# A change to a kernel

A Trainium2 kernel in Tile. Each change is traced through the code before it is run; then its result is given, and at the end why.

## The inputs

From the reference program:

~~~python
D_MODEL = 1024
BATCH = 1
SEQ = 2048
DEPTH = 1
D_MIX = D_MODEL
SB_HEADS = 8
SB_HEAD_DIM = 64
SB_WIDTH = SB_HEADS * SB_HEAD_DIM
DF_HEADS = 4
DF_HEAD_DIM = 64
DF_V_DIM = 2 * DF_HEAD_DIM
DF_QK_WIDTH = DF_HEADS * 2 * DF_HEAD_DIM
DF_WIDTH = DF_HEADS * DF_V_DIM
IN_COLS = 4 * SB_WIDTH + 2 * DF_QK_WIDTH + 2 * DF_WIDTH
BLOCK_Q = 128
EPS = 1e-6
kernel_name = "hybrid_stickbreak_diffattn_adaln_block"
_drawn_inputs = setup_inputs
def setup_inputs(seed: int = 0) -> dict:
    key = jax.random.key(seed)
    ks = jax.random.split(key, 16)
    f32 = jnp.float32
    d = D_MODEL
    return {
        "x": jax.random.normal(ks[0], (BATCH, SEQ, d), f32),
        "c": jax.random.normal(ks[1], (BATCH, d), f32),
        "norm_g": 1.0 + 0.02 * jax.random.normal(ks[2], (DEPTH, d), f32),
        "w_ada": 0.5 * d ** -0.5 * jax.random.normal(ks[3], (DEPTH, d, 3 * d), f32),
        "b_ada": 0.01 * jax.random.normal(ks[4], (DEPTH, 3 * d), f32),
        "w_in": d ** -0.5 * jax.random.normal(ks[5], (DEPTH, d, IN_COLS), f32),
        "q_norm_g": 1.0 + 0.02 * jax.random.normal(ks[6], (DEPTH, DF_HEAD_DIM), f32),
        "k_norm_g": 1.0 + 0.02 * jax.random.normal(ks[7], (DEPTH, DF_HEAD_DIM), f32),
        "lambda_q1": 0.1 * jax.random.normal(ks[8], (DEPTH, DF_HEAD_DIM), f32),
        "lambda_k1": 0.1 * jax.random.normal(ks[9], (DEPTH, DF_HEAD_DIM), f32),
        "lambda_q2": 0.1 * jax.random.normal(ks[10], (DEPTH, DF_HEAD_DIM), f32),
        "lambda_k2": 0.1 * jax.random.normal(ks[11], (DEPTH, DF_HEAD_DIM), f32),
        "subln_g": 1.0 + 0.02 * jax.random.normal(ks[12], (DEPTH, DF_V_DIM), f32),
        "w_out": D_MIX ** -0.5 * jax.random.normal(ks[13], (DEPTH, D_MIX, d), f32),
    }
def setup_inputs(seed=0):
    import zlib
    import numpy as np
    out = dict(_drawn_inputs(seed))
    spreads = {}
    factors = {'norm_g': 6.337,
     'b_ada': 6.082,
     'q_norm_g': 8.0,
     'k_norm_g': 8.0,
     'lambda_q1': 5.718,
     'lambda_k1': 64.0,
     'lambda_q2': 64.0,
     'subln_g': 36.298,
     'lambda_k2': 8.0}
    for name, (base, spread) in spreads.items():
        noise = np.random.default_rng([zlib.crc32(name.encode()), seed]).standard_normal(out[name].shape)
        drawn = base * np.exp(spread * noise) if base else spread * noise
        out[name] = __import__('jax').numpy.asarray(drawn.astype(out[name].dtype))
    for name, factor in factors.items():
        out[name] = (out[name] * factor).astype(out[name].dtype)
    return out
~~~

## The kernel

This version passes the check below. Lines that stand in the diff are not repeated here, as marked.

~~~python
from contextlib import ExitStack
import concourse.bass as bass
import concourse.tile as tile
from concourse import mybir
from concourse._compat import with_exitstack
F32 = mybir.dt.float32
F32R = mybir.dt.float32r
BF16 = mybir.dt.bfloat16
I32 = mybir.dt.int32
AF = mybir.ActivationFunctionType
ALU = mybir.AluOpType
AX = mybir.AxisListType
PSUM = bass.MemoryType.PSUM
DRAM = bass.MemoryType.DRAM
T = 2048
D = 1024
TH = 1024
KT = 8
NSB = 8
NDF = 4
EPS = 1e-6
LAM_INIT = 0.2
OUT_SCALE = 0.8
KAPPA_CAP = 2.0 ** 100
SLOPES = [2.0 ** (-2.0 * (h + 1)) for h in range(NDF)]
# ... lines 26 to 32 stand in the diff
    hpool = ctx.enter_context(tc.tile_pool(name="hpool", bufs=1))
    wpool = ctx.enter_context(tc.tile_pool(name="wpool", bufs=3))
    ppool = ctx.enter_context(tc.tile_pool(name="ppool", bufs=2))
# ... lines 36 to 45 stand in the diff
    nc.sync.dma_start(ident, identd)
    cc = ctile([128, KT], "cc")
    nc.sync.dma_start(cc, cT)
    badat = ctile([128, 24], "badat")
    nc.sync.dma_start(badat, b_ada)
    ngt = ctile([128, KT], "ngt")
    nc.sync.dma_start(ngt, normg)
    qgt = ctile([128, 1], "qgt")
    nc.sync.dma_start(qgt, qg)
    kgt = ctile([128, 1], "kgt")
    nc.sync.dma_start(kgt, kg)
    sgt = ctile([128, 1], "sgt")
    nc.sync.dma_start(sgt, subg)
    lamt = ctile([128, 4, 64], "lamt")
    nc.sync.dma_start(lamt, lam4.unsqueeze(0).broadcast_to([128, 4, 64]))
    maskf = ctile([128, 128], "maskf")
    nc.sync.dma_start(maskf, maskd)
    dist = ctile([128, T], "dist")
    ones = ctile([128, 1], "ones")
    nc.vector.memset(ones, 1.0)
    identb = ctile([128, 128], "identb", BF16)
    nc.vector.tensor_copy(identb, ident)
    maskb = ctile([128, 128], "maskb", BF16)
    nc.vector.tensor_copy(maskb, maskf)
    qgain = ctile([128, NDF], "qgain")
    for h in range(NDF):
        nc.vector.tensor_scalar(out=qgain[:, h:h + 1], in0=qgt, scalar1=0.125 / SLOPES[h],
                                scalar2=None, op0=ALU.mult)
    subg8 = ctile([128, 1], "subg8")
    nc.vector.tensor_scalar(out=subg8, in0=sgt, scalar1=OUT_SCALE, scalar2=None, op0=ALU.mult)
    lprod = ctile([128, 2, 64], "lprod")
    nc.vector.tensor_tensor(out=lprod, in0=lamt[:, 0::2, :], in1=lamt[:, 1::2, :], op=ALU.mult)
    ldot = ctile([128, 2], "ldot")
    nc.vector.reduce_sum(out=ldot, in_=lprod, axis=AX.X)
    lexp = ctile([128, 2], "lexp")
    nc.scalar.activation(lexp, ldot, AF.Exp)
    neglam = ctile([128, 1], "neglam")
    nc.vector.tensor_tensor(out=neglam, in0=lexp[:, 1:2], in1=lexp[:, 0:1], op=ALU.subtract)
    nc.vector.tensor_scalar(out=neglam, in0=neglam, scalar1=-LAM_INIT, scalar2=None, op0=ALU.add)
    def dtile(shape, name):
        return dram.tile(shape, F32, name=name, tag=name)
    kst = [[dtile([2, 2, 64, TH], f"kst{p}_{h}") for h in range(2)] for p in range(8)]
    qst = [[dtile([2, 2, 64, TH], f"qst{p}_{h}") for h in range(2)] for p in range(8)]
    vst = [[dtile([128, 8, 128], f"vst{p}_{h}") for h in range(2)] for p in range(NSB)]
    vdt = [[dtile([128, 8, 256], f"vdt{p}_{h}") for h in range(2)] for p in range(NDF)]
    gst = [[dtile([128, TH], f"gst{p}_{h}") for h in range(2)] for p in range(8)]
    mst = [[dtile([128, TH], f"mst{p}_{h}") for h in range(2)] for p in range(8)]
    def rsqrt(v, n):
        ti = col.tile([128, n], I32, name="rs_i", tag="rs_i")
        y = col.tile([128, n], F32, name="rs_y", tag="rs_y")
        t = col.tile([128, n], F32, name="rs_t", tag="rs_t")
        nc.vector.tensor_scalar(out=ti, in0=v.bitcast(I32), scalar1=1, scalar2=None,
                                op0=ALU.logical_shift_right)
        nc.vector.tensor_scalar(out=y.bitcast(I32), in0=ti, scalar1=-1, scalar2=0x5F3759DF,
                                op0=ALU.mult, op1=ALU.add)
        for _ in range(3):
            nc.vector.tensor_tensor(out=t, in0=y, in1=y, op=ALU.mult)
            nc.vector.tensor_tensor(out=t, in0=t, in1=v, op=ALU.mult)
            nc.vector.tensor_scalar(out=t, in0=t, scalar1=-0.5, scalar2=1.5,
                                    op0=ALU.mult, op1=ALU.add)
            nc.vector.tensor_tensor(out=y, in0=y, in1=t, op=ALU.mult)
        return y
    def big(name):
        return apool.tile([128, 1024], F32, name=name, tag="big", bufs=8)
    mod = ctile([128, 24], "mod")
# ... lines 111 to 117 stand in the diff
                                 rhs=cc[:, k:k + 1], start=True, stop=True)
        s = col.tile([128, 8], F32, name="adas", tag="adas")
        nc.vector.reduce_sum(out=s, in_=ps[:, 0:64].rearrange("p (j k) -> p j k", k=8), axis=AX.X)
# ... lines 121 to 161 stand in the diff
            raw = wpool.tile([128, 1024], F32, name="raw", tag="raw", bufs=2)
            rv = raw.rearrange("p (k c) -> p k c", c=256)
            nc.sync.dma_start(rv, w[kk * 512:(kk + 1) * 512, c0:c0 + 256].rearrange(
# ... lines 165 to 171 stand in the diff
    def mm3(ps, aH, aL, bH, bL, first, last):
        nc.tensor.matmul(ps, lhsT=aH, rhs=bH, start=first, stop=False)
        nc.tensor.matmul(ps, lhsT=aH, rhs=bL, start=False, stop=False)
        nc.tensor.matmul(ps, lhsT=aL, rhs=bH, start=False, stop=last)
    def split_store(ps, dst, scale=None):
        st = ppool.tile([128, 2, 512], F32R, name="stg", tag="stg")
        if scale is None:
            nc.scalar.copy(st[:, 0], ps)
            nc.vector.tensor_tensor(out=st[:, 1], in0=ps, in1=st[:, 0].bitcast(F32),
                                    op=ALU.subtract)
        else:
            nc.scalar.activation(st[:, 0], ps, AF.Copy, scale=scale)
            nc.vector.scalar_tensor_tensor(out=st[:, 1], in0=ps, scalar=scale,
                                           in1=st[:, 0].bitcast(F32), op0=ALU.mult,
                                           op1=ALU.subtract)
        for i in range(2):
            nc.sync.dma_start(dst[i], st[:, i].bitcast(F32))
    def proj_T(h, half, c0, evac):
        hH, hL = h
# ... lines 191 to 202 stand in the diff
        def f(ps, c, half, ch):
            p = (c - base) // 128
            t = dst[p][half]
            split_store(ps, [t[:, i, :, ch * 512:ch * 512 + 512] for i in range(2)])
        return f
    def ev_gate(ps, c, half, ch):
        st = ppool.tile([128, 2, 512], F32, name="stg", tag="stg")
        nc.scalar.activation(st[:, 0], ps, AF.Sigmoid)
        if c < C_DFG:
            kt = (c - C_SBG) // 128
            nc.vector.tensor_tensor(out=st[:, 1], in0=ps, in1=st[:, 0], op=ALU.mult)
        else:
            kt = 4 + (c - C_DFG) // 128
            nc.vector.scalar_tensor_tensor(out=st[:, 1], in0=ps, scalar=subg8, in1=st[:, 0],
                                           op0=ALU.mult, op1=ALU.mult)
        nc.sync.dma_start(gst[kt][half][:, ch * 512:ch * 512 + 512], st[:, 1])
    def proj_N(h, half, c0, evac):
        hH, hL = h
        w = load_w(w_in, c0)
        for b2 in range(4):
# ... lines 223 to 233 stand in the diff
        if c < C_DFQ:
            dst, nh, d, h0 = vst, 4, 64, (c - C_SBV) // 64
        else:
            dst, nh, d, h0 = vdt, 2, 128, (c - C_DFV) // 128
        st = ppool.tile([128, nh, 2, 2, d], F32R, name="stv", tag="stg")
        for i in range(2):
            src = ps[:, i * 256:(i + 1) * 256].rearrange("p (h d) -> p h d", d=d)
            nc.scalar.copy(st[:, :, i, 0, :], src)
            nc.vector.tensor_tensor(out=st[:, :, i, 1, :], in0=src,
                                    in1=st[:, :, i, 0, :].bitcast(F32), op=ALU.subtract)
        for h in range(nh):
            nc.sync.dma_start(dst[h0 + h][half][:, b2 * 2:b2 * 2 + 2, :],
                              st[:, h].rearrange("p b t d -> p b (t d)").bitcast(F32))
# ... lines 247 to 253 stand in the diff
            if b2 % 2 == 0:
                state["ss"] = col.tile([128, 16], F32, name="qss", tag="qss")
                state["t"] = []
            ss = state["ss"]
            nc.vector.reduce_sum(out=ss[:, (b2 % 2) * 8:(b2 % 2) * 8 + 8],
                                 in_=sq.rearrange("p (u d) -> p u d", d=64), axis=AX.X)
            state["t"].append(qn)
            if b2 % 2 == 0:
                return
            v = col.tile([128, 16], F32, name="qv", tag="qv")
            nc.vector.tensor_scalar(out=v, in0=ss, scalar1=1.0 / 64, scalar2=EPS,
                                    op0=ALU.mult, op1=ALU.add)
            y = rsqrt(v, 16)
            for i in range(2):
                q3 = state["t"][i].rearrange("p (u d) -> p u d", d=64)
                nc.gpsimd.tensor_tensor(out=q3, in0=q3,
                                        in1=y[:, i * 8:i * 8 + 8].unsqueeze(2).broadcast_to([128, 8, 64]),
                                        op=ALU.mult)
            ch = b2 // 2
            for s in range(2):
                tp = tps.tile([128, 512], F32, name="ps_q", tag="tr")
                for j in range(4):
                    src = state["t"][j // 2]
                    o = (j % 2) * 256 + s * 128
                    nc.tensor.transpose(tp[:, j * 128:(j + 1) * 128], src[:, o:o + 128], ident)
                hd = (c - (C_DFQ if isq else C_DFK)) // 128 + s
                t = (qst if isq else kst)[4 + hd][half]
                split_store(tp, [t[:, i, :, ch * 512:ch * 512 + 512] for i in range(2)],
                            qgain[:, hd:hd + 1] if isq else kgt[:, 0:1])
        return f
    def load_k(u, j):
        kt = apool.tile([128, 512], F32R, name="kc", tag="kc", bufs=8)
# ... lines 286 to 312 stand in the diff
        res = []
        for c0 in range(0, L, 1024):
            res.append((c0, min(1024, L - c0), min(1024, ext - c0)))
        return res
    def apply_v(pair, A, av, acol, vmm):
        i1 = 2 * pair + 1
        ng = i1 // 2 + 1
        order = list(range(ng - 1, -1, -1))
        for gi, g in enumerate(order):
            last = g == ng - 1
            tp = tps.tile([128, 512], F32, name="ps_t", tag="tr")
            aH = apool.tile([128, 512], F32R, name="aH", tag="aH", bufs=3)
            aL = apool.tile([128, 512], F32R, name="aL", tag="aL", bufs=3)
            blk = []
            for sl in range(2):
                sb = 2 * g + sl
                pos = (1 - sl) if last else sl
                blk.append((sb, pos * 256))
                for t in range(2):
                    if last and sl == 1 and t == 0:
                        continue
                    src = A[t][sb // 8]
                    so = (sb % 8) * 128
                    nc.tensor.transpose(tp[:, pos * 256 + t * 128:pos * 256 + t * 128 + 128],
                                        src[:, so:so + 128], ident)
            f0 = 128 if last else 0
            if last:
                nc.gpsimd.memset(aH[:, 0:128].bitcast(F32), 0.0)
                nc.gpsimd.memset(aL[:, 0:128].bitcast(F32), 0.0)
            nc.scalar.copy(aH[:, f0:], tp[:, f0:])
            nc.vector.tensor_tensor(out=aL[:, f0:], in0=tp[:, f0:], in1=aH[:, f0:].bitcast(F32),
                                    op=ALU.subtract)
            for bi, (sb, o) in enumerate(blk):
                vmm(av[:, acol:acol + 256], sb, aH[:, o:o + 256], aL[:, o:o + 256],
                    gi == 0 and bi == 0, gi == ng - 1 and bi == 1)
    def sb_head(h, half):
        nch = 2 * (half + 1)
        kch = [load_k(h, j) for j in range(nch)]
        vch = []
        for j in range(nch):
            vt = apool.tile([128, 4, 128], F32R, name="vc", tag="vc", bufs=8)
            nc.sync.dma_start(vt.bitcast(F32), vst[h][j // 2][:, (j % 2) * 4:(j % 2) * 4 + 4, :])
            vch.append(vt)
        p0 = (h % 2) * 64
        po = 64 - p0
        def vmm(o, sb, aH, aL, st, sp):
            v = vch[sb // 4][:, sb % 4]
# ... lines 360 to 382 stand in the diff
                                                     op0=ALU.mult, op1=ALU.bypass)
                        nc.vector.tensor_tensor(out=s[:, :n - 1], in0=s[:, :n - 1], in1=u[:, 1:n],
                                                op=ALU.mult)
                        if carry is not None:
                            nc.vector.tensor_tensor(out=s[:, n - 1:n], in0=s[:, n - 1:n], in1=carry,
                                                    op=ALU.mult)
                        carry = u[:, 0:1]
# ... lines 390 to 396 stand in the diff
            nc.gpsimd.tensor_tensor(out=tmp[p0:p0 + 64], in0=tmp[p0:p0 + 64], in1=gt[p0:p0 + 64],
                                    op=ALU.mult)
            nc.sync.dma_start(mst[h // 2][half][p0:p0 + 64, gs], tmp[p0:p0 + 64])
    def df_head(h, half):
        nch = 2 * (half + 1)
        sl = SLOPES[h]
        kch = [[load_k(8 + 2 * h + m, j) for j in range(nch)] for m in range(2)]
        vch = []
        for j in range(2 * nch):
            vt = apool.tile([128, 2, 256], F32R, name="vc", tag="vc", bufs=8)
            nc.sync.dma_start(vt.bitcast(F32), vdt[h][j // 4][:, (j % 4) * 2:(j % 4) * 2 + 2, :])
            vch.append(vt)
        def vmm(o, sb, aH, aL, st, sp):
            v = vch[sb // 2][:, sb % 2]
            nc.tensor.matmul(o, lhsT=v[:, 0:128], rhs=aH, start=st, stop=False)
# ... lines 412 to 418 stand in the diff
            av = aps_.tile([128, 512], F32, name="av", tag="av")
# ... lines 420 to 445 stand in the diff
                    for m in range(2):
                        for ci, (c0, n, ext) in enumerate(cl):
                            nc.scalar.activation(e[m][ci][:, :n], e[m][ci][:, :n], AF.Exp, scale=sl,
                                                 bias=nm[:, m:m + 1], accum_out=sm[:, ci, m:m + 1])
                    s2 = sm[:, 0, :]
                    if nk == 2:
                        st_ = col.tile([128, 2], F32, name="st", tag="st")
                        nc.vector.tensor_tensor(out=st_, in0=sm[:, 0, :], in1=sm[:, 1, :], op=ALU.add)
                        s2 = st_
                    rc = col.tile([128, 2], F32, name="rc", tag="rc")
                    nc.vector.reciprocal(rc, s2)
                    kp = col.tile([128, 1], F32, name="kp", tag="kp")
                    nc.vector.scalar_tensor_tensor(out=kp, in0=s2[:, 0:1], scalar=neglam[:, 0:1],
                                                   in1=rc[:, 1:2], op0=ALU.mult, op1=ALU.mult)
                    nc.vector.tensor_scalar(out=kp, in0=kp, scalar1=KAPPA_CAP, scalar2=-KAPPA_CAP,
                                            op0=ALU.min, op1=ALU.max)
                    nc.gpsimd.tensor_copy(r1[:, i % 4:i % 4 + 1], rc[:, 0:1])
                    for ci, (c0, n, ext) in enumerate(cl):
                        nc.vector.scalar_tensor_tensor(out=e[0][ci][:, :n], in0=e[1][ci][:, :n],
                                                       scalar=kp[:, 0:1], in1=e[0][ci][:, :n],
# ... lines 466 to 474 stand in the diff
            sp = tps.tile([128, 512], F32, name="ps_s", tag="tr")
            for j in range(4):
                nc.tensor.matmul(sp[:, j:j + 1], lhsT=sq[:, j * 128:(j + 1) * 128], rhs=ones,
                                 start=True, stop=True)
            rr = col.tile([128, 4], F32, name="rr", tag="rr")
            nc.vector.tensor_tensor(out=rr, in0=r1, in1=r1, op=ALU.mult)
            v = col.tile([128, 4], F32, name="ov", tag="ov")
            nc.vector.tensor_tensor(out=v, in0=sp[:, 0:4], in1=rr, op=ALU.mult)
            ok = col.tile([128, 4], F32, name="ook", tag="ook")
            nc.vector.tensor_scalar(out=ok, in0=v, scalar1=2.0 ** 96, scalar2=None, op0=ALU.is_lt)
            nc.vector.tensor_scalar(out=v, in0=v, scalar1=2.0 ** 96, scalar2=2.0 ** 25, op0=ALU.min,
                                    op1=ALU.mult)
            nc.vector.tensor_scalar(out=v, in0=v, scalar1=EPS, scalar2=None, op0=ALU.add)
            y = rsqrt(v, 4)
            nc.vector.tensor_tensor(out=y, in0=y, in1=ok, op=ALU.mult)
            nc.vector.tensor_tensor(out=y, in0=y, in1=r1, op=ALU.mult)
            fp = tps.tile([128, 512], F32, name="ps_f", tag="tr")
            for j in range(4):
                nc.tensor.transpose(fp[:, j * 128:(j + 1) * 128], y[:, j:j + 1].broadcast_to([128, 128]),
                                    ident)
# ... lines 495 to 530 stand in the diff
        proj_T(h, half, C_SBK + o, ev_qk(kst, C_SBK))
        proj_N(h, half, C_SBV + o, ev_v)
        proj_T(h, half, C_SBG + o, ev_gate)
    def df_proj(h, half):
        for grp in range(2):
            proj_T(h, half, C_DFG + grp * 256, ev_gate)
        for grp in range(2):
# ... lines 538 to 559 stand in the diff
    a = {k: np.asarray(v) for k, v in inputs.items()}
    p = np.arange(128)
# ... lines 562 to 568 stand in the diff
        "w_ada": np.ascontiguousarray(a["w_ada"][0]),
        "b_ada": np.ascontiguousarray(a["b_ada"][0].reshape(24, 128).T),
        "w_in": np.ascontiguousarray(a["w_in"][0]),
        "qg": np.ascontiguousarray(np.tile(a["q_norm_g"][0], 2).reshape(128, 1)),
        "kg": np.ascontiguousarray(np.tile(a["k_norm_g"][0], 2).reshape(128, 1)),
        "lam4": np.ascontiguousarray(np.stack([a["lambda_q1"][0], a["lambda_k1"][0],
                                               a["lambda_q2"][0], a["lambda_k2"][0]])),
        "subg": np.ascontiguousarray(a["subln_g"][0].reshape(128, 1)),
        "w_out": np.ascontiguousarray(a["w_out"][0]),
        "ident": np.eye(128, dtype=np.float32),
        "mask": np.where(p[None, :] < p[:, None], 0.0, -1e30).astype(np.float32),
        "dist": np.where(rel <= 0, rel, np.float32(-1e30)).astype(np.float32),
    }
def kernel(**inputs):
    import numpy as np
    import concourse.bacc as bacc
    from concourse.bass_utils import run_bass_kernel_spmd
    nc = bacc.Bacc("TRN2", target_bir_lowering=False, num_devices=1, dynamic_dma_scratch_size=1024)
    lay = _layout(inputs)
    arrays, args = {}, []
    for name in _INS:
        arr = lay[name]
        arrays[f"in_{name}"] = arr
        args.append(nc.dram_tensor(f"in_{name}", arr.shape, mybir.dt.from_np(arr.dtype),
                                   kind="ExternalInput").ap())
    args.append(nc.dram_tensor("out_T", (D, T), F32, kind="ExternalOutput").ap())
    with tile.TileContext(nc) as tc:
        build(tc, *args)
    r = run_bass_kernel_spmd(nc, [arrays], core_ids=[0])
    return np.ascontiguousarray(r.results[0]["out_T"].T)[None]
~~~

## The check

Each version is built for the chip and then run in the instruction-level simulator with its race detector on. The run must end, and the outputs must be finite and agree with the reference within bounds. A version can fail by a data race, a semaphore race, a deadlock, NaN or inf, wrong values, a read of memory that it has not written, or a refusal by the build. The simulator fills memory that was never written with NaN and refuses most reads of bytes that still belong to an earlier tile. Tile gives a tile its slot at its first write; tiles of one tag take their slots in the order in which the code first writes them, while other ready work may be reordered; a deadlock over slots is found when the kernel is built. The race detector takes semaphore waits and drains, with what follows from them, as order. Queue order serves between TensorE's matmuls and transposes, except in the row-tile case below; on another engine it does not order a compute instruction's write after an earlier compute instruction's read, whatever the distance. It also counts as data races, when nothing orders them, two engines on one PSUM bank and 32-partition quadrant, reads included; two matmuls from different row tiles of one tiling mode into one bank and quadrant; and two Pool instructions in which different Q7 cores both read or both write the same 16 partitions, the cores being counted from each operand's start partition. A wait on an engine's compute instruction covers its earlier compute instructions. Most reads of SBUF or PSUM bytes last written under another tensor's name are refused, padding included.

## Change 1, to the kernel above

~~~diff
--- before.py
+++ after.py
@@ -26,7 +26,7 @@
 C_SBQ, C_SBK, C_SBV, C_SBG = 0, 512, 1024, 1536
 C_DFQ, C_DFK, C_DFV, C_DFG = 2048, 2560, 3072, 3584
 @with_exitstack
-def build(ctx: ExitStack, tc, x, xT, cT, normg, w_ada, b_ada, w_in, qg, kg, lam4, subg, w_out,
+def build(ctx: ExitStack, tc, xT, cT, normg, w_ada, b_ada, w_in, qg, kg, lam4, subg, w_out,
           identd, maskd, distd, outT):
     nc = tc.nc
     cpool = ctx.enter_context(tc.tile_pool(name="cpool", bufs=1))
@@ -36,10 +36,10 @@
     apool = ctx.enter_context(tc.tile_pool(name="apool", bufs=2))
     col = ctx.enter_context(tc.tile_pool(name="col", bufs=4))
     dram = ctx.enter_context(tc.tile_pool(name="dram", bufs=1, space=DRAM))
-    zps = ctx.enter_context(tc.tile_pool(name="zps", bufs=2, space=PSUM))
+    zps = ctx.enter_context(tc.tile_pool(name="zps", bufs=3, space=PSUM))
     tps = ctx.enter_context(tc.tile_pool(name="tps", bufs=2, space=PSUM))
     aps_ = ctx.enter_context(tc.tile_pool(name="aps_", bufs=1, space=PSUM))
-    pps = ctx.enter_context(tc.tile_pool(name="pps", bufs=1, space=PSUM))
+    pps = ctx.enter_context(tc.tile_pool(name="pps", bufs=2, space=PSUM))
     def ctile(shape, name, dt=F32):
         return cpool.tile(shape, dt, name=name, tag=name)
     ident = ctile([128, 128], "ident")
@@ -111,7 +111,8 @@
     def ada(third):
         ps = pps.tile([128, 512], F32, name="ps_ada", tag="pj")
         for k in range(KT):
-            wt = wpool.tile([128, 1024], F32, name="raw", tag="raw", bufs=2)
+            wt = big("wada") if third < 2 else wpool.tile([128, 1024], F32, name="raw", tag="raw",
+                                                          bufs=2)
             nc.sync.dma_start(wt, w_ada[k * 128:(k + 1) * 128, third * 1024:(third + 1) * 1024])
             for j in range(8):
                 nc.tensor.matmul(ps[:, j * 8 + k:j * 8 + k + 1], lhsT=wt[:, j * 128:(j + 1) * 128],
@@ -121,41 +122,45 @@
         nc.vector.tensor_tensor(out=mod[:, third * 8:(third + 1) * 8], in0=s,
                                 in1=badat[:, third * 8:(third + 1) * 8], op=ALU.add)
     gmul = ctile([128, KT], "gmul")
-    def load_x(half, ch):
-        tiles = []
-        for b in range(4):
-            r0 = half * TH + ch * 512 + b * 128
-            xt = big("xt")
-            nc.sync.dma_start(xt, x[r0:r0 + 128, :])
-            jk = big("xjunk")
-            ss = col.tile([128, 1], F32, name="xss", tag="xss")
-            nc.scalar.activation(jk, xt, AF.Square, accum_out=ss)
-            v = col.tile([128, 1], F32, name="xv", tag="xv")
-            nc.vector.tensor_scalar(out=v, in0=ss, scalar1=1.0 / D, scalar2=EPS,
-                                    op0=ALU.mult, op1=ALU.add)
-            y = rsqrt(v, 1)
-            nc.vector.tensor_scalar(out=xt, in0=xt, scalar1=y, scalar2=None, op0=ALU.mult)
-            tiles.append(xt)
-        return tiles
-    def make_h(half):
-        hH = [hpool.tile([128, TH], F32R, name=f"hH{k}", tag=f"hH{k}") for k in range(KT)]
-        hL = [hpool.tile([128, TH], F32R, name=f"hL{k}", tag=f"hL{k}") for k in range(KT)]
-        for ch in range(2):
-            tiles = load_x(half, ch)
-            for k in range(KT):
-                ps = tps.tile([128, 512], F32, name="ps_x", tag="tr")
-                for b in range(4):
-                    nc.tensor.transpose(ps[:, b * 128:(b + 1) * 128],
-                                        tiles[b][:, k * 128:(k + 1) * 128], ident)
-                hf = ppool.tile([128, 512], F32, name="hf", tag="qn", bufs=3)
-                nc.scalar.activation(hf, ps, AF.Identity, scale=gmul[:, k:k + 1],
-                                     bias=mod[:, k:k + 1])
-                cs = slice(ch * 512, ch * 512 + 512)
-                nc.gpsimd.tensor_scalar(out=hH[k][:, cs], in0=hf, scalar1=1.0, scalar2=None,
-                                        op0=ALU.mult)
-                nc.vector.tensor_tensor(out=hL[k][:, cs], in0=hf, in1=hH[k][:, cs].bitcast(F32),
-                                        op=ALU.subtract)
-        return hH, hL
+    def stats(get):
+        ps = tps.tile([128, 512], F32, name="ps_x", tag="tr")
+        for k in range(KT):
+            sq = ppool.tile([128, 512], F32, name="xsq", tag="sq", bufs=1)
+            nc.scalar.activation(sq, get(k), AF.Square)
+            for j in range(4):
+                nc.tensor.matmul(ps[:, j * 8 + k:j * 8 + k + 1], lhsT=sq[:, j * 128:(j + 1) * 128],
+                                 rhs=ones, start=True, stop=True)
+        ss = col.tile([128, 4], F32, name="xss", tag="xss")
+        nc.vector.reduce_sum(out=ss, in_=ps[:, 0:32].rearrange("p (j k) -> p j k", k=8), axis=AX.X)
+        v = col.tile([128, 4], F32, name="xv", tag="xv")
+        nc.vector.tensor_scalar(out=v, in0=ss, scalar1=1.0 / D, scalar2=EPS, op0=ALU.mult,
+                                op1=ALU.add)
+        y = rsqrt(v, 4)
+        pb = tps.tile([128, 512], F32, name="ps_y", tag="tr")
+        for j in range(4):
+            nc.tensor.transpose(pb[:, j * 128:(j + 1) * 128], y[:, j:j + 1].broadcast_to([128, 128]),
+                                ident)
+        rb = ppool.tile([128, 512], F32, name="rb", tag="rb", bufs=2)
+        nc.scalar.copy(rb, pb)
+        return rb
+    def load_x(half, ch, k, pool, tag, bufs):
+        t0 = half * TH + ch * 512
+        xt = pool.tile([128, 512], F32, name="xt", tag=tag, bufs=bufs)
+        nc.sync.dma_start(xt, xT[k * 128:(k + 1) * 128, t0:t0 + 512])
+        return xt
+    def make_h(ch, rb, get, hH, hL):
+        for k in range(KT):
+            xt = get(k)
+            nc.vector.scalar_tensor_tensor(out=xt, in0=xt, scalar=gmul[:, k:k + 1], in1=rb,
+                                           op0=ALU.mult, op1=ALU.mult)
+            th = hpool.tile([128, 512], F32R, name=f"hH{k}_{ch}", tag=f"hH{k}_{ch}")
+            tl = hpool.tile([128, 512], F32R, name=f"hL{k}_{ch}", tag=f"hL{k}_{ch}")
+            nc.gpsimd.tensor_scalar(out=th, in0=xt, scalar1=mod[:, k:k + 1], scalar2=1.0,
+                                    op0=ALU.add, op1=ALU.mult)
+            nc.vector.scalar_tensor_tensor(out=tl, in0=xt, scalar=mod[:, k:k + 1],
+                                           in1=th.bitcast(F32), op0=ALU.add, op1=ALU.subtract)
+            hH[(k, ch)] = th
+            hL[(k, ch)] = tl
     def load_w(w, c0):
         res = []
         for kk in range(2):
@@ -165,7 +170,8 @@
                 "(k p) c -> p k c", p=128))
             wh = wpool.tile([128, 4, 256], F32R, name="wh", tag="wh")
             wl = wpool.tile([128, 4, 256], F32R, name="wl", tag="wl")
-            nc.gpsimd.tensor_scalar(out=wh, in0=rv, scalar1=1.0, scalar2=None, op0=ALU.mult)
+            nc.gpsimd.tensor_scalar(out=wh, in0=rv, scalar1=1.0, scalar2=0.0, op0=ALU.mult,
+                                    op1=ALU.add)
             nc.gpsimd.tensor_tensor(out=wl, in0=rv, in1=wh.bitcast(F32), op=ALU.subtract)
             res.append((wh, wl))
         return res
@@ -191,12 +197,11 @@
         w = load_w(w_in, c0)
         for s in range(2):
             for ch in range(2):
-                cs = slice(ch * 512, ch * 512 + 512)
                 ps = pps.tile([128, 512], F32, name="ps_p", tag="pj")
                 for k in range(KT):
                     wh, wl = w[k // 4]
                     ws = slice(s * 128, s * 128 + 128)
-                    mm3(ps, wh[:, k % 4, ws], wl[:, k % 4, ws], hH[k][:, cs], hL[k][:, cs],
+                    mm3(ps, wh[:, k % 4, ws], wl[:, k % 4, ws], hH[(k, ch)], hL[(k, ch)],
                         k == 0, k == KT - 1)
                 evac(ps, c0 + s * 128, half, ch)
     def ev_qk(dst, base):
@@ -223,11 +228,12 @@
             ps = pps.tile([128, 512], F32, name="ps_n", tag="pj")
             for i in range(2):
                 tb = b2 * 2 + i
-                tsl = slice(tb * 128, tb * 128 + 128)
+                tsl = slice((tb % 4) * 128, (tb % 4) * 128 + 128)
+                c = tb // 4
                 o = ps[:, i * 256:(i + 1) * 256]
                 for k in range(KT):
                     wh, wl = w[k // 4]
-                    mm3(o, hH[k][:, tsl], hL[k][:, tsl], wh[:, k % 4], wl[:, k % 4],
+                    mm3(o, hH[(k, c)][:, tsl], hL[(k, c)][:, tsl], wh[:, k % 4], wl[:, k % 4],
                         k == 0, k == KT - 1)
             evac(ps, c0, half, b2)
     def ev_v(ps, c, half, b2):
@@ -247,7 +253,7 @@
     def ev_dqk(isq):
         state = {}
         def f(ps, c, half, b2):
-            qn = ppool.tile([128, 512], F32, name="qn", tag="qn", bufs=3)
+            qn = ppool.tile([128, 512], F32, name="qn", tag="qn", bufs=4)
             nc.scalar.copy(qn, ps)
             sq = ppool.tile([128, 512], F32, name="sq", tag="sq", bufs=1)
             nc.gpsimd.tensor_tensor(out=sq, in0=qn, in1=qn, op=ALU.mult)
@@ -286,27 +292,27 @@
         nc.sync.dma_start(kt.bitcast(F32), kst[u // 2][j // 2][u % 2, :, :, (j % 2) * 512:(j % 2) * 512 + 512]
                           .rearrange("l p t -> (l p) t"))
         return kt
-    def load_q(u, quad):
-        qt = apool.tile([128, 2, 512], F32R, name="qc", tag="qc", bufs=3)
-        src = qst[u // 2][quad // 2]
-        qs = (quad % 2) * 512
+    def load_q(u, pair):
+        qt = apool.tile([128, 2, 256], F32R, name="qc", tag="qc", bufs=5)
+        src = qst[u // 2][pair // 4]
+        qs = (pair % 4) * 256
         for i in range(2):
-            nc.sync.dma_start(qt[:, i].bitcast(F32), src[u % 2, i, :, qs:qs + 512].unsqueeze(0)
-                              .broadcast_to([2, 64, 512]))
+            nc.sync.dma_start(qt[:, i].bitcast(F32), src[u % 2, i, :, qs:qs + 256].unsqueeze(0)
+                              .broadcast_to([2, 64, 256]))
         return qt
-    def scores(q, kch, i, c0, n, ext, mask):
-        ps = zps.tile([128, 1024], F32, name="ps_z", tag="z")
-        tl = slice((i % 4) * 128, (i % 4) * 128 + 128)
-        segs = [(o, min(512, ext - o)) for o in range(0, ext, 512)]
-        dg = i * 128 - c0
+    def scores(q, kch, i, k0, w, mask):
+        ps = zps.tile([128, 512], F32, name="ps_z", tag="z")
+        tl = slice((i % 2) * 128, (i % 2) * 128 + 128)
+        dg = i * 128 - k0
+        hm = mask and 0 <= dg < w
         for pt in range(2):
-            for (o, w) in segs:
-                hm = mask and o <= dg < o + w
-                nc.tensor.matmul(ps[:, o:o + w], lhsT=q[:, pt, tl], rhs=kch[(c0 + o) // 512][:, :w],
-                                 start=pt == 0, stop=(pt == 1 and not hm))
-        if mask and 0 <= dg < ext:
+            nc.tensor.matmul(ps[:, :w], lhsT=q[:, pt, tl], rhs=kch[k0 // 512][:, :w],
+                             start=pt == 0, stop=(pt == 1 and not hm))
+        if hm:
             nc.tensor.matmul(ps[:, dg:dg + 128], lhsT=identb, rhs=maskb, start=False, stop=True)
         return ps
+    def segs(n, ext):
+        return [(o, min(512, n - o), min(512, ext - o)) for o in range(0, n, 512)]
     def chunks(i):
         L = (i + 1) * 128
         ext = (i // 2 + 1) * 256
@@ -360,23 +366,24 @@
             nc.tensor.matmul(o, lhsT=v, rhs=aH, start=st, stop=False)
             nc.tensor.matmul(o, lhsT=v, rhs=aL, start=False, stop=sp)
         for quad in range(2 * half, 2 * half + 2):
-            q = load_q(h, quad)
             gt = apool.tile([128, 512], F32, name="gt", tag="gt", bufs=1)
             gs = slice((quad % 2) * 512, (quad % 2) * 512 + 512)
             nc.sync.dma_start(gt[p0:p0 + 64], gst[h // 2][half][p0:p0 + 64, gs])
             av = aps_.tile([128, 512], F32, name="av", tag="av")
             for pi in range(2):
                 pair = quad * 2 + pi
+                q = load_q(h, pair)
                 A = []
                 for i in (2 * pair, 2 * pair + 1):
                     chs = {}
                     carry = None
                     for (c0, n, ext) in reversed(chunks(i)):
-                        ps = scores(q, kch, i, c0, n, ext, True)
                         u = big("u")
                         s = big("s")
-                        nc.scalar.activation(u[:, :n], ps[:, :n], AF.Sigmoid, scale=-0.125)
-                        nc.scalar.activation(s[:, :n], ps[:, :n], AF.Sigmoid, scale=0.125)
+                        for (o, w, we) in reversed(segs(n, ext)):
+                            ps = scores(q, kch, i, c0 + o, we, True)
+                            nc.scalar.activation(u[:, o:o + w], ps[:, :w], AF.Sigmoid, scale=-0.125)
+                            nc.scalar.activation(s[:, o:o + w], ps[:, :w], AF.Sigmoid, scale=0.125)
                         ur = u[:, :n][:, ::-1]
                         nc.vector.tensor_tensor_scan(out=ur, data0=ur, data1=ur,
                                                      initial=1.0 if carry is None else carry,
@@ -390,7 +397,7 @@
                         chs[c0 // 1024] = s
                     A.append(chs)
                 apply_v(pair, A, av, pi * 256, vmm)
-            tmp = apool.tile([128, 512], F32, name="ot", tag="ot", bufs=2)
+            tmp = apool.tile([128, 512], F32, name="ot", tag="ot", bufs=3)
             nc.scalar.copy(tmp[p0:p0 + 64], av[po:po + 64])
             nc.vector.tensor_tensor(out=tmp[p0:p0 + 64], in0=av[p0:p0 + 64], in1=tmp[p0:p0 + 64],
                                     op=ALU.add)
@@ -412,7 +419,6 @@
             nc.tensor.matmul(o, lhsT=v[:, 0:128], rhs=aL, start=False, stop=False)
             nc.tensor.matmul(o, lhsT=v[:, 128:256], rhs=aH, start=False, stop=sp)
         for quad in range(2 * half, 2 * half + 2):
-            q = [load_q(8 + 2 * h + m, quad) for m in range(2)]
             gt = apool.tile([128, 512], F32, name="gt", tag="gt", bufs=1)
             gs = slice((quad % 2) * 512, (quad % 2) * 512 + 512)
             nc.sync.dma_start(gt, gst[4 + h][half][:, gs])
@@ -420,26 +426,30 @@
             r1 = col.tile([128, 4], F32, name="r1", tag="r1")
             for pi in range(2):
                 pair = quad * 2 + pi
+                q = [load_q(8 + 2 * h + m, pair) for m in range(2)]
                 A = []
                 for i in (2 * pair, 2 * pair + 1):
                     cl = chunks(i)
                     nk = len(cl)
-                    mx = col.tile([128, nk, 2], F32, name="mx", tag="mx")
+                    ns = (128 * i + 639) // 512
+                    mx = col.tile([128, 2, ns], F32, name="mx", tag="mx")
                     e = [[None] * nk for _ in range(2)]
                     for m in range(2):
                         for ci, (c0, n, ext) in enumerate(cl):
-                            ps = scores(q[m], kch[m], i, c0, n, ext, False)
                             et = big("e")
-                            d0 = 1920 - 128 * i + c0
-                            nc.vector.tensor_tensor_reduce(
-                                out=et[:, :n], in0=ps[:, :n], in1=dist[:, d0:d0 + n], scale=1.0,
-                                scalar=-3e38, op0=ALU.add, op1=ALU.max,
-                                accum_out=mx[:, ci, m:m + 1])
+                            for (o, w, we) in segs(n, ext):
+                                ps = scores(q[m], kch[m], i, c0 + o, we, False)
+                                d0 = 1920 - 128 * i + c0 + o
+                                j = (c0 + o) // 512
+                                nc.vector.tensor_tensor_reduce(
+                                    out=et[:, o:o + w], in0=ps[:, :w], in1=dist[:, d0:d0 + w],
+                                    scale=1.0, scalar=-3e38, op0=ALU.add, op1=ALU.max,
+                                    accum_out=mx[:, m, j:j + 1])
                             e[m][ci] = et
                     nm = col.tile([128, 2], F32, name="nm", tag="nm")
-                    m0 = mx[:, 0, :]
-                    if nk == 2:
-                        nc.vector.tensor_tensor(out=nm, in0=mx[:, 0, :], in1=mx[:, 1, :], op=ALU.max)
+                    m0 = mx[:, :, 0]
+                    if ns > 1:
+                        nc.vector.reduce_max(out=nm, in_=mx, axis=AX.X)
                         m0 = nm
                     nc.vector.tensor_scalar(out=nm, in0=m0, scalar1=-sl, scalar2=None, op0=ALU.mult)
                     sm = col.tile([128, nk, 2], F32, name="sm", tag="sm")
@@ -466,9 +476,9 @@
                                                        op0=ALU.mult, op1=ALU.add)
                     A.append(e[0])
                 apply_v(pair, A, av, pi * 256, vmm)
-            o = apool.tile([128, 512], F32, name="ot", tag="ot", bufs=2)
+            o = apool.tile([128, 512], F32, name="ot", tag="ot", bufs=3)
             nc.scalar.copy(o, av)
-            sq = apool.tile([128, 512], F32, name="osq", tag="osq", bufs=1)
+            sq = apool.tile([128, 512], F32, name="osq", tag="ot", bufs=3)
             nc.gpsimd.tensor_scalar(out=sq, in0=o, scalar1=2.0 ** 75, scalar2=-2.0 ** 75,
                                     op0=ALU.min, op1=ALU.max)
             nc.scalar.activation(sq, sq, AF.Square, scale=2.0 ** -16)
@@ -495,36 +505,43 @@
             nc.vector.tensor_tensor(out=o, in0=fp, in1=o, op=ALU.mult)
             nc.gpsimd.tensor_tensor(out=o, in0=o, in1=gt, op=ALU.mult)
             nc.sync.dma_start(mst[4 + h][half][:, gs], o)
-    def out_proj(half):
-        mH = [hpool.tile([128, TH], F32R, name=f"hH{k}", tag=f"hH{k}") for k in range(KT)]
-        mL = [hpool.tile([128, TH], F32R, name=f"hL{k}", tag=f"hL{k}") for k in range(KT)]
+    def load_m(half, ch, mH, mL):
         for k in range(KT):
-            raw = wpool.tile([128, 1024], F32, name="raw", tag="raw", bufs=2)
-            nc.sync.dma_start(raw, mst[k][half])
-            nc.gpsimd.tensor_scalar(out=mH[k], in0=raw, scalar1=1.0, scalar2=None, op0=ALU.mult)
-            nc.gpsimd.tensor_tensor(out=mL[k], in0=raw, in1=mH[k].bitcast(F32), op=ALU.subtract)
+            raw = wpool.tile([128, 512], F32, name="rawm", tag="raw", bufs=2)
+            nc.sync.dma_start(raw, mst[k][half][:, ch * 512:ch * 512 + 512])
+            th = hpool.tile([128, 512], F32R, name=f"mH{k}_{ch}", tag=f"hH{k}_{ch}")
+            tl = hpool.tile([128, 512], F32R, name=f"mL{k}_{ch}", tag=f"hL{k}_{ch}")
+            nc.gpsimd.tensor_scalar(out=th, in0=raw, scalar1=1.0, scalar2=0.0, op0=ALU.mult,
+                                    op1=ALU.add)
+            nc.vector.tensor_tensor(out=tl, in0=raw, in1=th.bitcast(F32), op=ALU.subtract)
+            mH[(k, ch)] = th
+            mL[(k, ch)] = tl
+    def out_proj(half, chs):
+        mH, mL = {}, {}
+        for ch in chs:
+            load_m(half, ch, mH, mL)
         for g in range(4):
             w = load_w(w_out, g * 256)
             for s in range(2):
                 dt_ = g * 2 + s
-                for ch in range(2):
-                    cs = slice(ch * 512, ch * 512 + 512)
-                    ts_ = slice(half * TH + ch * 512, half * TH + ch * 512 + 512)
-                    xo = ppool.tile([128, 512], F32, name="xo", tag="qn", bufs=3)
-                    nc.sync.dma_start(xo, xT[dt_ * 128:(dt_ + 1) * 128, ts_])
+                for ch in chs:
+                    xo = load_x(half, ch, dt_, ppool, "qn", 4)
                     ps = pps.tile([128, 512], F32, name="ps_o", tag="pj")
                     for k in range(KT):
                         wh, wl = w[k // 4]
                         ws = slice(s * 128, s * 128 + 128)
-                        mm3(ps, wh[:, k % 4, ws], wl[:, k % 4, ws], mH[k][:, cs], mL[k][:, cs],
+                        mm3(ps, wh[:, k % 4, ws], wl[:, k % 4, ws], mH[(k, ch)], mL[(k, ch)],
                             k == 0, k == KT - 1)
                     nc.vector.scalar_tensor_tensor(out=xo, in0=ps, scalar=mod[:, 16 + dt_:17 + dt_],
                                                    in1=xo, op0=ALU.mult, op1=ALU.add)
-                    nc.sync.dma_start(outT[dt_ * 128:(dt_ + 1) * 128, ts_], xo)
+                    t0 = half * TH + ch * 512
+                    nc.sync.dma_start(outT[dt_ * 128:(dt_ + 1) * 128, t0:t0 + 512], xo)
+    xa = [[load_x(0, ch, k, apool, ("kc", "vc")[ch], 8) for k in range(KT)] for ch in range(2)]
     ada(1)
     ada(0)
     nc.vector.scalar_tensor_tensor(out=gmul, in0=mod[:, 8:16], scalar=1.0, in1=ngt, op0=ALU.add,
                                    op1=ALU.mult)
+    rbs = [stats(lambda k: xa[ch][k]) for ch in range(2)]
     def sb_proj(h, half, grp):
         o = grp * 256
         proj_T(h, half, C_SBQ + o, ev_qk(qst, C_SBQ))
@@ -538,22 +555,29 @@
             proj_N(h, half, C_DFQ + grp * 256, ev_dqk(True))
             proj_N(h, half, C_DFK + grp * 256, ev_dqk(False))
             proj_N(h, half, C_DFV + grp * 256, ev_v)
+    h = ({}, {})
+    for ch in range(2):
+        make_h(ch, rbs[ch], lambda k: xa[ch][k], *h)
+    nc.sync.dma_start(dist, distd)
     for half in range(2):
-        h = make_h(half)
-        if half == 0:
-            nc.sync.dma_start(dist, distd)
         for grp in range(2):
             sb_proj(h, half, grp)
-            if half == 0 and grp == 0:
-                ada(2)
             for hd in range(4 * grp, 4 * grp + 4):
                 sb_head(hd, half)
+        if half == 0:
+            ada(2)
         df_proj(h, half)
+        if half == 0:
+            rbs = [stats(lambda k: load_x(1, ch, k, ppool, "qn", 4)) for ch in range(2)]
+            h = ({}, {})
+            for ch in range(2):
+                make_h(ch, rbs[ch], lambda k: load_x(1, ch, k, ppool, "qn", 4), *h)
         for hd in range(NDF):
             df_head(hd, half)
-    for half in range(2):
-        out_proj(half)
-_INS = ["x", "xT", "cT", "normg", "w_ada", "b_ada", "w_in", "qg", "kg", "lam4", "subg", "w_out",
+    out_proj(0, (0, 1))
+    out_proj(1, (0,))
+    out_proj(1, (1,))
+_INS = ["xT", "cT", "normg", "w_ada", "b_ada", "w_in", "qg", "kg", "lam4", "subg", "w_out",
         "ident", "mask", "dist"]
 def _layout(inputs):
     import numpy as np
@@ -562,7 +586,6 @@
     j = np.arange(T)
     rel = (j[None, :] - 1920 - p[:, None]).astype(np.float32)
     return {
-        "x": np.ascontiguousarray(a["x"][0]),
         "xT": np.ascontiguousarray(a["x"][0].T),
         "cT": np.ascontiguousarray(a["c"][0].reshape(KT, 128).T),
         "normg": np.ascontiguousarray(a["norm_g"][0].reshape(KT, 128).T),
~~~

### Trace

1. The diff, hunk by hunk.
   - `build` and `_INS`/`_layout`: input `x` goes; `xT` stays.
   - PSUM pools: `zps` 2→3, `pps` 1→2; `ps_z` shrinks from 1024 to 512 columns.
   - `ada`: thirds 0 and 1 load into tag `big`, third 2 into `raw`.
   - `load_x`/`make_h` are replaced by `stats`, `load_x`, `make_h`: tags `tr`, `sq`, new `rb` (2), `hH{k}_{ch}`/`hL{k}_{ch}`, `kc`, `vc`, `qn`.
   - `load_w`: a second ALU op on `wh`.
   - `proj_T`, `proj_N`: tiles are indexed by `(k, ch)`.
   - `ev_dqk`: `qn` 3→4.
   - `load_q`: per pair, `[128, 2, 256]`, `qc` 3→5.
   - `scores`/`segs`: one bank per call.
   - `sb_head`, `df_head`: segment loops, `mx` as `[128, 2, ns]`, `ot` 2→3, and `osq` moves into `ot`.
   - `out_proj`: `load_m` by chunk, called for (0,(0,1)), (1,(0,)), (1,(1,)).
   - Driver: `xa` is preloaded into `kc`/`vc`, `ada(2)` moves, half 1's h is made after `df_proj(h, 0)`.

2. PSUM. Before: `z` 2 × 4096 B = 4 banks, `tr` 2, `av` 1, `pj` 1, total 8. After: `z` 3 × 2048 B = 3, `tr` 2, `av` 1, `pj` 2, total 8. The PSUM skill page gives 8 banks of 2 KiB, so this closes.

3. Prologue. `xa` takes 8 `kc` and 8 `vc` slots of 2048 B, all written by DMA. Is any slot needed again before its tile is finished with? The last readers are the two `make_h` calls, and the first `load_k` comes after them in `sb_head`. `ada(1)` and `ada(0)` use 16 `big` tiles through 8 slots, each released by its eight matmuls. No cycle. `lambda k: xa[ch][k]` is called inside the same iteration that binds `ch`, so the late binding does no harm.

4. `stats` arithmetic. For k=0 the columns are 0, 8, 16, 24; for k=7 they are 7, 15, 23, 31. All 32 columns are written before `ps[:, 0:32]` is read. Each matmul is its own group with `start=True, stop=True`, so clearing the bank's bits loses no partial sum. The reduction over k gives `[128, 4]`, token block by token block. The transpose of a broadcast column puts y[token] on the free axis of every partition, which matches `xT`'s layout. `make_h` forms x·gmul·rb in place, then adds `mod[:, k]`, the shift, which is third 0. The math agrees with the old path.

5. Reading `xt` in `stats` and then overwriting it in `make_h` crosses ScalarE and VectorE; Tile tracks that write-after-read. Half 1 loads `xT` afresh twice through `qn`, with one consuming sequence per tile. `hH{k}_{ch}` for half 1 is first written after `df_proj(h, 0)`, the last reader of half 0's tiles. This closes.

6. Scores for i=0: `chunks` gives n=128, ext=256; `segs` gives (0,128,256), and the mask lands at dg=0. For i=5: L=768, ext=768; segments (0,512,512), (512,256,256); the second has k0=512, dg=128, inside w=256. For i=15, chunk c0=1024: n=1024, segments (0,512,512), (512,512,512); dg=384 for the second. `kch[k0 // 512]` is right each time, and `stop` moves to the mask matmul only when `hm` holds.

7. `mx` for i=3: ns = (384+639)//512 = 1, matching n=512. For i=4: 1151//512 = 2. For i=15: 2559//512 = 4. Every column j is written, so the reduce sees no unwritten element. With ns=1, `m0 = mx[:, :, 0]` is `[128, 2]`. This closes.

8. `load_q` for pair 5: `pair // 4` = 1, qs = 256; `tl` from `i % 2` picks 0:128 or 128:256. In `df_head` two `qc` tiles are live per pair, against five slots. This closes.

9. SBUF. The changed tags alter a tight total: does it still fit? All pools are entered on `ctx`, so all are live together. After the change, bytes per partition:
   - `hpool`: 32 tags × 2048 = 65536.
   - `wpool`: `raw` 2 × 4096 = 8192; `wh` 3 × 4096 = 12288; `wl` 12288; total 32768.
   - `ppool`: `stg` 2 × 4096 = 8192; `qn` 4 × 2048 = 8192; `sq` 2048; `rb` 2 × 2048 = 4096; total 22528.
   - `apool`: `big` 8 × 4096 = 32768; `kc` 16384; `vc` 16384; `qc` 5 × 2048 = 10240; `aH` 6144; `aL` 6144; `gt` 2048; `ot` 3 × 2048 = 6144; total 96256.
   These four come to 217088.

10. `cpool`, unpadded: `dist` 8192, `lamt` 1024, `ident` 512, `maskf` 512, `lprod` 512, `identb` 256, `maskb` 256, `badat` 96, `mod` 96, `cc`, `ngt`, `gmul` 32 each, `qgain` 16, `ldot` and `lexp` 8 each, and five... the single-column tiles are `qgt`, `kgt`, `sgt`, `ones`, `subg8`, `neglam`, six at 4 bytes, 24. Sum: 11608. Running total 228696.

11. `col`, four slots per tag: `rs_i`, `rs_y`, `rs_t`, `qss`, `qv` at 64; `adas` 32; `mx` 32; `xss`, `xv`, `sm`, `rr`, `ov`, `ook`, `r1` at 16; `nm`, `st`, `rc` at 8; `kp` 4. That is 320 + 64 + 112 + 24 + 4 = 524, times four = 2096. Total 230792.

12. The limit. The Trainium skill's SBUF page gives 224 KiB active per partition, 229376 B, before the DMA descriptor scratch. The kernel asks for `dynamic_dma_scratch_size=1024`, which can only lower it. The new total is 1416 B over even without scratch or padding.

13. Is the count contradicted by the passing kernel? Before: `hpool` 65536, `wpool` 32768, `ppool` 8192 + 6144 + 2048 = 16384, `apool` 32768 + 32768 + 12288 + 12288 + 2048 + 4096 + 2048 = 98304; together 212992. With `cpool` 11608 and `col` (484 × 4 = 1936) that makes 226536, 2840 B below 229376 and 1816 below it with 1024 of scratch. So the count agrees with a passing build. The change adds 2048 (`qn`) and 4096 (`rb`), saves 2048 (`qc`), leaves `ot` plus `osq` at 6144, and adds 160 in `col`: +4256, more than the 2840 available. Omitted lines are unchanged, so any tile there raises both totals alike.

14. Remaining places. `load_m` reuses the `hH`/`hL` tags after their last projection use; `raw` mixes 4096 and 2048 B tiles, each reading only its own bytes. `osq` and `o` are two live `ot` tiles of three. In `load_w`, x·1.0+0.0 keeps the value. GpSimd's new operands are all in SBUF. No fault here.

15. Weighing. The dataflow, PSUM banks and slot order all close. The one finding is the space total, which does not depend on the schedule and is met while pools are placed, before any simulation. The forecast is a refusal by the build for lack of SBUF. The remaining doubt is whether the allocator reserves every tag of every pool at once, as the slot rules imply.

Verdict before the run: the build refuses it (chance of passing: 6 in 100).

### Result

The version was refused by the build.

~~~text
ValueError: Not enough space for pool "apool" with 94 kb per partition, max_allocated=0 in MemoryType.SB. There was 93.28125 kb per partition left
  Pool allocated at kernel.py:36
  line 619, in kernel: build(tc, *args)
~~~

## Trying a fix

Steps 9 to 13 found this: step 9's 96256 B for "apool" are the message's 94 kb, against 93.28125 kb (95520 B) left. "col" still follows, so 736 B is not enough. Two fewer `qc` slots free 4096 B, and each pair still has its two.

~~~diff
--- before.py
+++ after.py
@@ -294,5 +294,5 @@
         return kt
     def load_q(u, pair):
-        qt = apool.tile([128, 2, 256], F32R, name="qc", tag="qc", bufs=5)
+        qt = apool.tile([128, 2, 256], F32R, name="qc", tag="qc", bufs=3)
         src = qst[u // 2][pair // 4]
         qs = (pair % 4) * 256
~~~

`apool` falls to 92160 B, leaving 3360 B of the 95520. With 32-byte padding the printed `col` tags take 736 B times four, 2944 B, so 416 B remain. Three `qc` slots cover the two tiles a `df_head` pair holds; a next pair's loads wait only on earlier matmuls, so no slot cycle forms. The remaining risk is a race or value fault that the refusal hid, since nothing past pool placement has run. Chance of passing: 83 in 100.

The patched version passed the check.

The patch cures the fault: fewer bytes are requested, and the run passed, though not on a chip. The 416 B margin itself is unmeasured. It gives up the two added `qc` slots, so fewer later pairs can be loaded ahead, but keeps the split per pair. "wait only on earlier matmuls" is false: those loads also wait for the stores into `qst`. Taking one slot each from `qn` and `qc` would free as much, not run.

## Why change 1 failed

The pools of `build` are entered on `ctx` and stay open together. Each reserves all the slots of all its tags, whatever the schedule, and must fit in what the pools before it left; the message shows that rule, and the 32 B padding is Tile's slot rule. The kernel before the change fitted by a margin smaller than what `qn` and `rb` add net of `qc`.

On a chip. The build refuses this version, so no program exists and nothing reaches a chip.

The trace in hindsight. Steps 9 to 13 decided it, by the right cause. Step 13 is false in "adds 160 in `col`: +4256": `xss`, `xv` and `mx` fill 32 B slots before and after, so `col` does not grow and the change adds 4096. "2840 B below" is also wrong once tiles are padded: the space in the message then puts the passing kernel at 416 spare, the same total as the patched version's. Its "Omitted lines are unchanged" is false too: every line left out of the printed kernel stands in the diff, which changes many of them; the totals already count their tiles. The failing total in step 12 leaves padding out, as it says. The result settles step 15's doubt: pools are reserved whole, and the refusal falls at `apool`, before `col`. Padding and the 1024 scratch explain all but 160 B of the space left; no printed line accounts for those. The passing run shows no second fault behind the refusal.

To carry over. When a change adds slots or tags, or enlarges tiles, in a nearly full SBUF, sum the slots of every open pool in bytes, each slot as large as its tag's largest tile padded to 32 B per partition, and count the pools entered later, since curing the pool named in the message may leave the next one without room.
